# A change to a kernel

A Trainium2 kernel in Tile for eight cores. Each change is traced through the code before it is run; then its result is given, and at the end why.

## The inputs

From the reference program:

~~~python
D_MODEL = 1024
BATCH = 1
SEQ = 256
DEPTH = 2
N_RET_HEADS = 4
RET_QK_DIM = D_MODEL // N_RET_HEADS
RET_V_DIM = 2 * RET_QK_DIM
RET_QK_TOTAL = N_RET_HEADS * RET_QK_DIM
RET_V_TOTAL = N_RET_HEADS * RET_V_DIM
RET_IN_WIDTH = 2 * RET_QK_TOTAL + 2 * RET_V_TOTAL
RET_CHUNK = 128
ROPE_BASE = 10000.0
POOL_WINDOWS = (2, 4, 8, 16)
POOL_GROUPS = len(POOL_WINDOWS)
POOL_GROUP_WIDTH = D_MODEL // POOL_GROUPS
D_FF = ((8 * D_MODEL // 3 + 255) // 256) * 256
N_EXPERTS = 8
TOP_K = 2
D_FF_EXPERT = 7 * D_MODEL // 2
MOE_BLOCK = 256
N_MOD = 6
EPS = 1e-6
N_A = (DEPTH + 1) // 2
N_B = DEPTH // 2
kernel_name = 'hybrid_retention_pool_moe_adaln'
_drawn_inputs = setup_float32
def setup_float32(seed: int = 0) -> dict:
    key = jax.random.key(0)
    ks = jax.random.split(key, 24)
    f32 = jnp.float32
    nrm = lambda k, shape, s: jax.random.normal(k, shape, f32) * s
    D = D_MODEL
    return {
        'x': nrm(ks[0], (BATCH, SEQ, D), 1.0),
        'c': nrm(ks[1], (BATCH, D), 1.0),
        'ada_w': nrm(ks[2], (DEPTH, D, N_MOD * D), 0.5 * D ** -0.5),
        'ada_b': nrm(ks[3], (DEPTH, N_MOD * D), 0.01),
        'norm_gain': 1.0 + nrm(ks[4], (DEPTH, 2, D), 0.05),
        'ret_w_in': nrm(ks[5], (N_A, D, RET_IN_WIDTH), D ** -0.5),
        'ret_gn_gain': 1.0 + nrm(ks[6], (N_A, RET_V_TOTAL), 0.05),
        'ret_w_out': nrm(ks[7], (N_A, RET_V_TOTAL, D), RET_V_TOTAL ** -0.5),
        'ffn_w_gate': nrm(ks[8], (N_A, D, D_FF), D ** -0.5),
        'ffn_w_up': nrm(ks[9], (N_A, D, D_FF), D ** -0.5),
        'ffn_w_down': nrm(ks[10], (N_A, D_FF, D), D_FF ** -0.5),
        'pool_w': nrm(ks[11], (N_B, POOL_GROUPS, POOL_GROUP_WIDTH, POOL_GROUP_WIDTH), POOL_GROUP_WIDTH ** -0.5),
        'pool_b': nrm(ks[12], (N_B, POOL_GROUPS, POOL_GROUP_WIDTH), 0.01),
        'pool_scale': 1.0 + nrm(ks[13], (N_B, D), 0.1),
        'moe_router': nrm(ks[14], (N_B, D, N_EXPERTS), D ** -0.5),
        'moe_w_gate': nrm(ks[15], (N_B, N_EXPERTS, D, D_FF_EXPERT), D ** -0.5),
        'moe_w_up': nrm(ks[16], (N_B, N_EXPERTS, D, D_FF_EXPERT), D ** -0.5),
        'moe_w_down': nrm(ks[17], (N_B, N_EXPERTS, D_FF_EXPERT, D), D_FF_EXPERT ** -0.5),
        'final_norm_gain': 1.0 + nrm(ks[18], (D,), 0.05),
    }
def setup_float32(seed=0):
    import zlib
    import numpy as np
    out = dict(_drawn_inputs(seed))
    spreads = {}
    factors = {'ada_b': 3.062, 'ret_gn_gain': 5.315, 'pool_b': 23.048, 'pool_scale': 2.676}
    for name, (base, spread) in spreads.items():
        noise = np.random.default_rng([zlib.crc32(name.encode()), seed]).standard_normal(out[name].shape)
        drawn = base * np.exp(spread * noise) if base else spread * noise
        out[name] = __import__('jax').numpy.asarray(drawn.astype(out[name].dtype))
    for name, factor in factors.items():
        out[name] = (out[name] * factor).astype(out[name].dtype)
    return out
def setup_inputs():
    return {k: jnp.asarray(v).astype(jnp.bfloat16) for k, v in setup_float32(0).items()}
~~~

## The kernel

This version passes the check below. Parts that the changes do not touch are left out, as marked.

~~~python
import numpy as np
import ml_dtypes
import concourse.bass as bass
from concourse import mybir
A8 = ("core_a", "core_b", "hbm")
BF = mybir.dt.bfloat16
F32 = mybir.dt.float32
ALU = mybir.AluOpType
ACT = mybir.ActivationFunctionType
AX = mybir.AxisListType
G8 = [list(range(8))]
# ... lines 12 to 19 stand in the diff
        "ffn_w_up": (None, None, A8),
        "ffn_w_down": (None, A8, None),
        "pool_w": (None, ("core_a", "core_b"), None, "hbm"),
        "pool_b": (None, ("core_a", "core_b"), "hbm"),
        "pool_scale": (None, A8),
        "moe_router": (None, A8, None),
        "moe_w_gate": (None, A8, None, None),
        "moe_w_up": (None, A8, None, None),
        "moe_w_down": (None, A8, None, None),
    }
def _consts():
    bf = ml_dtypes.bfloat16
    half = 128
    inv = 10000.0 ** (-np.arange(half, dtype=np.float64) / half)
    ang = inv[:, None] * np.arange(256)[None, :]
    cs = np.concatenate([np.cos(ang), np.cos(ang), np.sin(ang), np.sin(ang)], axis=1)
    ident = np.eye(128)
    lstrict = np.triu(np.ones((128, 128)), 1)
    iota = np.tile(np.arange(128)[None, :], (128, 1))
    zsel = np.zeros((128, 240))
    for p in range(128):
        zsel[p, 112 + p % 16] = 1.0
    x3sel = np.zeros((128, 2, 64))
    for r in range(8):
        for a in range(16):
            x3sel[r * 16 + a, r % 2, (r // 2) * 16 + a] = 1.0
    x3w = np.zeros((128, 2, 192))
    x3w[:, :, 64:128] = x3sel
    qsum = np.zeros((128, 128))
    for p in range(128):
# ... lines 50 to 52 left out
    shared_a = np.concatenate([ident], axis=1)
    shared_b = cs
    shared_c = np.concatenate([lstrict, iota, zsel, x3w.reshape(128, 384), qsum], axis=1)
    t = np.arange(256)
    dec = np.zeros((4, 128, 2, 256))
    band = np.zeros((4, 128, 2, 256))
    for h in range(4):
        lg = np.log1p(-(2.0 ** (-5.0 - h)))
        w = (2, 4, 8, 16)[h]
        for j in range(256):
            d = np.where(t >= j, np.exp(lg * np.maximum(t - j, 0)), 0.0) / 16.0
            dec[h, j % 128, j // 128] = d
            b = np.where((t >= j) & (t - j < w), 1.0 / np.minimum(t + 1.0, w), 0.0)
            b[j] -= 1.0
            band[h, j % 128, j // 128] = b
    sel = np.zeros((8, 8, 128))
    oh = np.zeros((8, 128, 8))
    for k in range(8):
        for r in range(8):
            sel[k, r, :] = 1.0 if r // 2 == k // 2 else 0.0
        oh[k, :, k] = 1.0
    f = lambda a: np.ascontiguousarray(a.astype(bf))
    return dict(a=f(shared_a), b=f(shared_b), c=f(shared_c), dec=f(dec), band=f(band),
                sel=np.ascontiguousarray(sel.astype(np.float32)), oh=np.ascontiguousarray(oh.astype(np.float32)))
def kernel(tc, ins, outs):
    nc = tc.nc
    C = _consts()
    T = {k: nc.inline_tensor(v, name="cst_" + k) for k, v in C.items()}
    SYNC = mybir.DependencyInfo(mybir.DependencyClass.Sync, mybir.DependencyReason.DATA)
    pool = tc.sbuf_pool(name="main", bufs=1)
    with pool as P, tc.sbuf_pool(name="wts", bufs=18) as W, tc.psum_pool(name="ps", bufs=8) as PS:
        def blk():
            return W.tile([128, 4096], BF, tag="w8", name="w8")
        def bank(dtype=F32):
            return PS.tile([128, 512 if dtype == F32 else 1024], dtype, tag="b", name="bk")
        def mm(out, l, r, start, stop):
            nc.tensor.matmul(out, lhsT=l, rhs=r, start=start, stop=stop)
        pid = nc.sync.partition_id()
        hid = nc.sync.snap(pid // 2)
# ... lines 92 to 163 stand in the diff
        sload(band[:], T["band"][bass.ds(hid, 1)].rearrange("o p c f -> (o p) c f"))
        cc_ = P.tile([128, 1008], BF, name="cc_")
        sload(cc_[:], T["c"][:, :])
        lstrict, iota = cc_[:, 0:128], cc_[:, 128:256]
        zsel, qsum = cc_[:, 256:496], cc_[:, 880:1008]
        x3w = cc_[:, 496:880].rearrange("p (h f) -> p h f", h=2)
        oh = P.tile([128, 8], F32, name="oh")
        sload(oh[:], T["oh"][bass.ds(pid, 1)].rearrange("o p f -> (o p) f"))
        rw = P.tile([128, 8], BF, name="rw")
        sload(rw[:], ins["moe_router"][0])
        fgain = P.tile([128, 256], BF, name="fgain")
        fgn = ins["final_norm_gain"].rearrange("(q f) -> q f", q=4)
        for q in range(4):
            for c in range(2):
                sload(fgain[c * 64 + q * 16:c * 64 + q * 16 + 16], fgn[q:q + 1, :].broadcast_to([16, 256]))
        n_early = len(stream)
        WG = ins["moe_w_gate"][0, 0].rearrange("(kc p) f -> p kc f", p=128)
        WU = ins["moe_w_up"][0, 0].rearrange("(kc p) f -> p kc f", p=128)
        WD = ins["moe_w_down"][0, 0].rearrange("(b p) f -> p b f", p=128)
        NG = 7
# ... lines 184 to 194 stand in the diff
        ones8 = P.tile([8, 128], F32, name="ones8")
# ... lines 196 to 201 stand in the diff
        nc.tensor.transpose(tp[:, 0:8], cact[:], ident[0:8, 0:8])
# ... lines 203 to 229 stand in the diff
            with tc.collective(replica_groups=G8, shared_outs=outs_, sems=1) as cc:
                (r,) = cc.sems
                tot = 0
# ... lines 233 to 270 stand in the diff
                    mm(bb[:, b * 256:b * 256 + 256], w[:, kc, b * 128:b * 128 + 128], hn[:, kc, :], kc == 0, kc == 7)
# ... lines 272 to 279 stand in the diff
        vs = P.tile([128, 2, 256], BF, tag="t1", bufs=10, name="vs")
        nc.vector.tensor_copy(out=vs[:].rearrange("p a f -> p (a f)"), in_=bv[:])
        sg0 = P.tile([128, 2, 256], BF, tag="t1", bufs=10, name="sg0")
# ... lines 283 to 289 stand in the diff
        for z in range(2):
            nc.vector.tensor_mul(out=m1[:, z], in0=qk[:, z], in1=cs[:, 0:2])
            nc.vector.tensor_mul(out=m2[:, z], in0=qk[:, z], in1=cs[:, 2:4])
            nc.vector.tensor_sub(out=rq[:, z, 0], in0=m1[:, z, 0], in1=m2[:, z, 1])
            nc.vector.tensor_add(out=rq[:, z, 1], in0=m2[:, z, 0], in1=m1[:, z, 1])
        bs = bank()
        for d in range(2):
            mm(bs[:, 0:256], rq[:, 1, d, 0:128], rq[:, 0, d, :], d == 0, d == 1)
        for d in range(2):
            mm(bs[:, 256:384], rq[:, 1, d, 128:256], rq[:, 0, d, 128:256], d == 0, d == 1)
        pt = P.tile([128, 384], BF, name="pt")
        nc.vector.tensor_mul(out=pt[:, 0:256], in0=bs[:, 0:256], in1=dec[:, 0])
        nc.vector.tensor_mul(out=pt[:, 256:384], in0=bs[:, 256:384], in1=dec[:, 1, 128:256])
        bo = bank()
        for b in range(2):
            mm(bo[:, b * 256:b * 256 + 128], vs[:, 0, b * 128:b * 128 + 128], pt[:, 0:128], True, True)
            mm(bo[:, b * 256 + 128:b * 256 + 256], vs[:, 0, b * 128:b * 128 + 128], pt[:, 128:256], True, False)
            mm(bo[:, b * 256 + 128:b * 256 + 256], vs[:, 1, b * 128:b * 128 + 128], pt[:, 256:384], False, True)
        ob = P.tile([128, 512], BF, tag="t1", bufs=10, name="ob")
        nc.vector.tensor_copy(out=ob[:], in_=bo[:])
        osq = P.tile([128, 512], BF, tag="t1", bufs=10, name="osq")
        nc.scalar.activation(osq[:], bo[:], ACT.Square)
        bst = bank()
        for b in range(2):
            mm(bst[0:1, 0:256], ones[:, 0:1], ob[:, b * 256:b * 256 + 256], b == 0, b == 1)
        for b in range(2):
            mm(bst[0:1, 256:512], ones[:, 0:1], osq[:, b * 256:b * 256 + 256], b == 0, b == 1)
# ... lines 317 to 343 stand in the diff
                bb = bank()
                for b2 in range(2):
                    b = bp * 2 + b2
                    for i, (l, r) in enumerate(chunks):
                        mm(bb[:, b2 * 256:b2 * 256 + 256], l[:, b * 128:b * 128 + 128], r, i == 0, i == len(chunks) - 1)
                dst = part[:, bp * 2:bp * 2 + 2].rearrange("p a f -> p (a f)")
                if bp % 2 == 0:
# ... lines 351 to 368 stand in the diff
            for kc in range(8):
                mm(bb[0:fn, 0:256], fg[:, kc, f0:f0 + fn], hn2[:, kc, :], kc == 0, kc == 7)
            for kc in range(8):
                mm(bb[0:fn, 256:512], fu[:, kc, f0:f0 + fn], hn2[:, kc, :], kc == 0, kc == 7)
# ... lines 373 to 394 stand in the diff
                mm(bz[:, c * 128:c * 128 + 128], hp[:, kc, c * 128:c * 128 + 128], pw[:, kc, :], kc == 0, kc == 1)
        zt = P.tile([128, 256], BF, tag="thb", bufs=5, name="zt")
        nc.vector.tensor_copy(out=zt[:], in_=bz[:, 0:256])
        x2b = P.tile([128, 256], F32, tag="t1", bufs=10, name="x2b")
        nc.vector.tensor_scalar(out=x2b[:], in0=x2[:], scalar1=gb[:], scalar2=None, op0=ALU.add)
        by = bank()
        mm(by[:, 0:128], zt[:, 0:128], band[:, 0, 0:128], True, True)
        mm(by[:, 128:256], zt[:, 0:128], band[:, 0, 128:256], True, False)
        mm(by[:, 128:256], zt[:, 128:256], band[:, 1, 128:256], False, True)
# ... lines 404 to 425 stand in the diff
        nc.scalar.copy(out=x3b[:], in_=x3[:])
        bt = bank(BF)
        for c in range(2):
            nc.tensor.transpose(bt[:, c * 128:c * 128 + 128], u4b[:, c * 128:c * 128 + 128], ident[:])
        for c in range(2):
# ... lines 431 to 437 stand in the diff
            r0, r1, r2 = cc.sems
            i0 = cc.remote_dma_broadcast_einops(str_[:], stt[:], remote_sem=r0, repeat="R p f -> S p R f")
            i1 = cc.remote_dma_broadcast_einops(h4[:], utx[:, 0:2], remote_sem=r1, repeat="R p c f -> S p R c f")
            i2 = 0
            for c in range(2):
                i2 += cc.remote_dma_broadcast_einops(xr[:, c], utx[:, 2 + c], remote_sem=r2, rearrange="R (S a) f -> S (R a) f")
            cc.wait_inc(r0, i0, acquire=[str_[:]])
            cc.wait_inc(r1, i1, acquire=[h4[:]])
            cc.wait_inc(r2, i2, acquire=[xr[:]])
        sm = P.tile([128, 26], F32, name="sm")
        nc.vector.tensor_reduce(out=sm[:], in_=str_[:, :, 0:26].rearrange("p r f -> p f r"), axis=AX.X, op=ALU.add)
        sd4 = P.tile([128, 2], F32, name="sd4")
        nc.scalar.activation(sd4[:], sm[:, 16:18], ACT.Sqrt, bias=epst[:], scale=1.0 / 1024)
        rs4 = P.tile([128, 2], F32, name="rs4")
        nc.vector.reciprocal(out=rs4[:], in_=sd4[:])
        lg = P.tile([128, 2, 8], F32, name="lg")
        mx = P.tile([128, 2, 8], F32, name="mx")
        le = P.tile([128, 2], F32, name="le")
        lt = P.tile([128, 2, 8], F32, name="lt")
        for c in range(2):
            nc.vector.scalar_tensor_tensor(out=lg[:, c], in0=sm[:, c * 8:c * 8 + 8], scalar=rs4[:, c:c + 1], in1=sm[:, 18:26],
                                           op0=ALU.mult, op1=ALU.add)
            nc.vector.max(out=mx[:, c], in_=lg[:, c])
            nc.vector.tensor_mul(out=lt[:, c], in0=lg[:, c], in1=oh[:])
        nc.vector.tensor_reduce(out=le[:], in_=lt[:], axis=AX.X, op=ALU.add)
        mask = P.tile([128, 2], F32, name="mask")
        nc.vector.tensor_tensor(out=mask[:], in0=le[:], in1=mx[:, :, 1], op=ALU.is_ge)
        maskb = P.tile([128, 2], BF, name="maskb")
        nc.vector.tensor_copy(out=maskb[:], in_=mask[:])
        bp_ = bank()
        mm(bp_[:, 0:1], lstrict, maskb[:, 0:1], True, True)
        mm(bp_[:, 1:2], lstrict, maskb[:, 1:2], True, False)
        mm(bp_[:, 1:2], ones[:], maskb[:, 0:1], False, True)
        posm = P.tile([128, 2], F32, name="posm")
        big = P.tile([128, 2], F32, name="big")
        nc.vector.tensor_scalar(out=big[:], in0=mask[:], scalar1=-1000.0, scalar2=1000.0, op0=ALU.mult, op1=ALU.add)
        nc.vector.tensor_add(out=posm[:], in0=bp_[:, 0:2], in1=big[:])
        Gr = P.tile([128, 2, 128], BF, tag="thb", bufs=5, name="Gr")
        for c in range(2):
            nc.vector.tensor_scalar(out=Gr[:, c], in0=iota, scalar1=posm[:, c:c + 1], scalar2=rs4[:, c:c + 1],
                                    op0=ALU.is_equal, op1=ALU.mult)
        df = P.tile([128, 2], F32, name="df")
        nc.vector.tensor_sub(out=df[:], in0=mx[:, :, 0], in1=mx[:, :, 1])
        th = P.tile([128, 2], F32, name="th")
        nc.scalar.activation(th[:], df[:], ACT.Tanh, scale=0.5)
        ist = P.tile([128, 2], F32, name="ist")
        nc.vector.tensor_tensor(out=ist[:], in0=le[:], in1=mx[:, :, 0], op=ALU.is_ge)
        nc.vector.tensor_scalar(out=ist[:], in0=ist[:], scalar1=1.0, scalar2=-0.5, op0=ALU.mult, op1=ALU.add)
        gt = P.tile([128, 2], F32, name="gt")
        nc.vector.tensor_mul(out=gt[:], in0=ist[:], in1=th[:])
        nc.vector.tensor_scalar(out=gt[:], in0=gt[:], scalar1=0.5, scalar2=None, op0=ALU.add)
        Gg = P.tile([128, 2, 128], BF, tag="thb", bufs=5, name="Gg")
        for c in range(2):
            nc.vector.tensor_scalar(out=Gg[:, c], in0=iota, scalar1=posm[:, c:c + 1], scalar2=gt[:, c:c + 1],
                                    op0=ALU.is_equal, op1=ALU.mult)
        bh = [bank(), bank()]
        for r in range(8):
            for c in range(2):
                mm(bh[r // 4][:, (r % 4) * 128:(r % 4) * 128 + 128], h4[:, r, c, :], Gr[:, c], c == 0, c == 1)
        he = P.tile([128, 8, 128], BF, name="he")
# ... lines 498 to 506 stand in the diff
        GT = P.tile([128, 2, 128], BF, name="GT")
        nc.vector.tensor_copy(out=GT[:].rearrange("p c f -> p (c f)"), in_=btg[:, 0:256])
        g2bc = P.tile([128, 1024], F32, tag="ur", name="g2bc")
        for hh in range(2):
# ... lines 511 to 524 stand in the diff
                    for kc in range(8):
                        mm(bgt[:, b * 128:b * 128 + 128], tg[:, kc, b * 128:b * 128 + 128], he[:, kc], kc == 0, kc == 7)
                    for kc in range(8):
                        mm(but[:, b * 128:b * 128 + 128], tu[:, kc, b * 128:b * 128 + 128], he[:, kc], kc == 0, kc == 7)
                sl = P.tile([128, 512], F32, tag="t2", bufs=5, name="sl")
                nc.scalar.activation(sl[:], bgt[:], ACT.Silu)
                ac = P.tile([128, 512], BF, tag="t1", bufs=10, name="ac")
                nc.vector.tensor_mul(out=ac[:], in0=sl[:], in1=but[:])
                for b in range(4):
                    st_, sp_ = (g == 0 and b == 0), (g == NG - 1 and b == 3)
                    mm(by0[:], ac[:, b * 128:b * 128 + 128], td[:, b, 0:512], st_, sp_)
                    mm(by1[:], ac[:, b * 128:b * 128 + 128], td[:, b, 512:1024], st_, sp_)
            ys = P.tile([128, 1024], BF, tag="t2", bufs=5, name="ys")
            nc.vector.tensor_mul(out=ys[:, 0:512], in0=by0[:], in1=g2bc[:, 0:512])
            nc.vector.tensor_mul(out=ys[:, 512:1024], in0=by1[:], in1=g2bc[:, 512:1024])
            part = P.tile([128, 2, 1024], BF, tag="part", name="part")
            for c in range(2):
                for hh in range(2):
                    bb = bank()
                    mm(bb[:], GT[:, c], ys[:, hh * 512:hh * 512 + 512], True, True)
                    if hh == 0:
                        nc.vector.tensor_copy(out=part[:, c, 0:512], in_=bb[:])
                    else:
                        nc.scalar.copy(out=part[:, c, 512:1024], in_=bb[:])
            rec = P.tile([128, 2, 1024], BF, tag="rec", name="rec")
            exchange([(rec[:, c], part[:, c], "rearrange", "R (S a) f -> S (R a) f") for c in range(2)])
            bx = bank()
            for c in range(2):
                for q in range(4):
                    o = 112 - (c * 64 + q * 16)
                    mm(bx[:, 0:256], zsel[:, o:o + 128], rec[:, c, q * 256:q * 256 + 256], c == 0 and q == 0, False)
            for c in range(2):
                for hf in range(2):
                    o = 64 - c * 64
                    mm(bx[:, hf * 128:hf * 128 + 128], x3w[:, hf, o:o + 128], xr[:, c, :], False, c == 1 and hf == 1)
            fsq = P.tile([128, 256], F32, tag="t1", bufs=10, name="fsq")
            fss = P.tile([128, 1], F32, name="fss")
            nc.scalar.activation(fsq[:], bx[:, 0:256], ACT.Square, accum_out=fss[:])
            fsb = P.tile([128, 1], BF, name="fsb")
            nc.vector.tensor_copy(out=fsb[:], in_=fss[:])
            bf_ = bank()
            mm(bf_[:, 0:1], qsum, fsb[:], True, True)
            fsd = P.tile([128, 1], F32, name="fsd")
            nc.scalar.activation(fsd[:], bf_[:, 0:1], ACT.Sqrt, bias=epst[:], scale=1.0 / 1024)
            frs = P.tile([128, 1], F32, name="frs")
            nc.vector.reciprocal(out=frs[:], in_=fsd[:])
            fo = P.tile([128, 256], BF, tag="thb", bufs=5, name="fo")
            nc.vector.scalar_tensor_tensor(out=fo[:], in0=bx[:, 0:256], scalar=frs[:], in1=fgain[:], op0=ALU.mult, op1=ALU.mult)
            fr = P.tile([128, 8, 256], BF, tag="ur", name="fr")
            exchange([(fr[:], fo[:], "repeat", "R p f -> S p R f")])
# ... lines 575 to 579 left out
~~~

## The check

Each version is built for the chip and then run in the instruction-level simulator with its race detector on. The run must end, and the outputs must be finite and agree with the reference within bounds. A version can fail by a data race, a semaphore race, a deadlock, NaN or inf, wrong values, a read of memory that it has not written, or a refusal by the build. The simulator fills memory that was never written with NaN and refuses most reads of bytes that still belong to an earlier tile. Tile gives a tile its slot at its first write; tiles of one tag take their slots in the order in which the code first writes them, while other ready work may be reordered; a deadlock over slots is found when the kernel is built. The race detector takes semaphore waits and drains, with what follows from them, as order. Queue order serves between TensorE's matmuls and transposes, except in the row-tile case below; on another engine it does not order a compute instruction's write after an earlier compute instruction's read, whatever the distance. It also counts as data races, when nothing orders them, two engines on one PSUM bank and 32-partition quadrant, reads included; two matmuls from different row tiles of one tiling mode into one bank and quadrant; and two Pool instructions in which different Q7 cores both read or both write the same 16 partitions, the cores being counted from each operand's start partition. A wait on an engine's compute instruction covers its earlier compute instructions. Most reads of SBUF or PSUM bytes last written under another tensor's name are refused, padding included.

## Change 1, to the kernel above

~~~diff
--- before.py
+++ after.py
@@ -12,8 +12,6 @@
 EPS = 1e-6
 def input_shard_spec():
     return {
-        "x": (None, None, A8),
-        "norm_gain": (None, None, A8),
         "ret_gn_gain": (None, A8),
         "ret_w_out": (None, A8, None),
         "ffn_w_gate": (None, None, A8),
@@ -92,72 +90,78 @@
         pidv = nc.vector.partition_id()
         slot0 = nc.vector.snap((pidv // 2) * 2)
         pida = nc.scalar.partition_id()
+        c8 = P.tile([8, 128], BF, name="c8")
+        nc.scalar.dma_start(out=c8[:], in_=ins["c"].rearrange("o (a f) -> (o a) f", a=8))
         ident = P.tile([128, 128], BF, name="ident")
         nc.scalar.dma_start(out=ident[:], in_=T["a"][:, :])
-        c8 = P.tile([8, 128], BF, name="c8")
-        nc.scalar.dma_start(out=c8[:], in_=ins["c"].rearrange("o (a f) -> (o a) f", a=8))
+        rows = P.tile([128, 128], BF, name="rows")
+        nc.scalar.dma_start(out=rows[0:96], in_=ins["ada_b"].rearrange("l (m f) -> (l m) f", f=128))
+        nc.scalar.dma_start(out=rows[96:128], in_=ins["norm_gain"].rearrange("l j (s f) -> (l j s) f", f=128))
+        rows2 = P.tile([4, 128], BF, name="rows2")
+        nc.gpsimd.dma_start(out=rows2[0:2], in_=ins["ret_gn_gain"].rearrange("o (b f) -> (o b) f", b=2))
+        nc.gpsimd.dma_start(out=rows2[2:3], in_=ins["pool_b"].rearrange("o g f -> (o g) f"))
+        nc.gpsimd.dma_start(out=rows2[3:4], in_=ins["pool_scale"][:, :])
         xin = P.tile([128, 2, 128], BF, name="xin")
-        nc.gpsimd.dma_start(out=xin[:], in_=ins["x"][0].rearrange("(c p) f -> p c f", p=128))
-        rows = P.tile([32, 128], BF, name="rows")
-        ab = ins["ada_b"].rearrange("l (m s f) -> (l m) s f", m=6, s=8)
-        nc.vector.memset(rows[:], 0.0)
-        nc.scalar.dma_start(out=rows[0:12], in_=ab[:, bass.ds(pida, 1), :])
-        nc.scalar.dma_start(out=rows[12:16], in_=ins["norm_gain"].rearrange("l j f -> (l j) f"))
-        nc.gpsimd.dma_start(out=rows[16:18], in_=ins["ret_gn_gain"].rearrange("o (b f) -> (o b) f", b=2))
-        nc.gpsimd.dma_start(out=rows[18:19], in_=ins["pool_b"].rearrange("o g f -> (o g) f"))
-        nc.gpsimd.dma_start(out=rows[19:20], in_=ins["pool_scale"][:, :])
-        def ada_src(l, m0, m1):
-            return ins["ada_w"][l].rearrange("(kc p) (m s f) -> p kc m s f", p=128, m=6, s=8)[:, :, m0:m1, bass.ds(pid, 1), :]
-        aw = {}
         stream = []
+        DEPTH = 4
         def sload(out, in_):
             i = nc.sync.dma_start(out=out, in_=in_)
+            if len(stream) >= DEPTH:
+                tc.add_manual_dep(i.ins, stream[-DEPTH].ins.name, SYNC, reason="stream depth")
             stream.append(i)
             return i
         def part_(t, o, n, **kw):
             v = t[:, o:o + n]
             return v.rearrange("p (a f) -> p a f", **kw) if kw else v
-        def load_ada(t, o, l, m):
-            v = part_(t, o, 1024, a=8)
-            sload(v, ins["ada_w"][l].rearrange("(kc p) (m s f) -> p kc m s f", p=128, m=6, s=8)[:, :, m, bass.ds(pid, 1), :])
-            aw[l, m] = v
+        def kload(dst, src, pieces):
+            n = dst.shape[1]
+            st = n // pieces
+            for i in range(pieces):
+                sload(dst[:, i * st:(i + 1) * st], src[:, i * st:(i + 1) * st])
+        adv = [ins["ada_w"][l].rearrange("(kc p) f -> p kc f", p=128) for l in range(2)]
+        B0 = blk()
+        aA = part_(B0, 0, 2048, a=8)
+        kload(aA, adv[0][:, :, bass.ds(pid * 256, 256)], 2)
+        BX = blk()
+        xf = part_(BX, 0, 2048, a=2)
+        xsrc = ins["x"][0].rearrange("(c p) f -> p c f", p=128)
+        kload(xf, xsrc, 2)
+        xT = part_(BX, 2048, 2048, a=8)
         win = ins["ret_w_in"][0].rearrange("(kc p) f -> p kc f", p=128)
-        B0 = blk()
-        load_ada(B0, 0, 0, 0)
-        load_ada(B0, 1024, 0, 1)
         B1 = blk()
         wq, wk = part_(B1, 0, 2048, a=8), part_(B1, 2048, 2048, a=8)
-        sload(wq, win[:, :, bass.ds(hid * 256, 256)])
-        sload(wk, win[:, :, bass.ds(hid * 256 + 1024, 256)])
-        B2 = blk()
-        wv, wg = part_(B2, 0, 2048, a=8), part_(B2, 2048, 2048, a=8)
-        sload(wv, win[:, :, bass.ds(pid * 256 + 2048, 256)])
-        sload(wg, win[:, :, bass.ds(pid * 256 + 4096, 256)])
-        B8 = blk()
-        cs = part_(B8, 2048, 1024, a=4)
+        kload(wq, win[:, :, bass.ds(hid * 256, 256)], 2)
+        kload(wk, win[:, :, bass.ds(hid * 256 + 1024, 256)], 2)
+        cs = part_(B0, 2048, 1024, a=4)
         sload(cs, T["b"].rearrange("p (a f) -> p a f", a=4))
-        dec = part_(B8, 3072, 512, a=2)
+        dec = part_(B0, 3072, 512, a=2)
         sload(dec, T["dec"][bass.ds(hid, 1)].rearrange("o p c f -> (o p) c f"))
         sel = P.tile([8, 128], F32, name="sel")
         sload(sel[:], T["sel"][bass.ds(pid, 1)].rearrange("o p f -> (o p) f"))
+        B2 = blk()
+        wv, wg = part_(B2, 0, 2048, a=8), part_(B2, 2048, 2048, a=8)
+        kload(wv, win[:, :, bass.ds(pid * 256 + 2048, 256)], 2)
+        kload(wg, win[:, :, bass.ds(pid * 256 + 4096, 256)], 2)
         B3 = blk()
         wo = part_(B3, 0, 2048, a=2)
-        sload(wo, ins["ret_w_out"][0].rearrange("(c p) f -> p c f", p=128))
-        load_ada(B0, 2048, 0, 2)
-        load_ada(B0, 3072, 0, 3)
-        load_ada(B3, 2048, 0, 4)
-        load_ada(B3, 3072, 0, 5)
+        kload(wo, ins["ret_w_out"][0].rearrange("(c p) f -> p c f", p=128), 2)
+        sload(xin[:], xsrc[:, :, bass.ds(pid * 128, 128)])
+        BB = blk()
+        aB = part_(BB, 0, 4096, a=8)
+        kload(aB, adv[0][:, :, bass.ds(pid * 512 + 2048, 512)], 4)
         B4, B5, B6 = blk(), blk(), blk()
         fg = part_(B4, 0, 2816, a=8)
-        sload(fg, ins["ffn_w_gate"][0].rearrange("(kc p) f -> p kc f", p=128))
+        kload(fg, ins["ffn_w_gate"][0].rearrange("(kc p) f -> p kc f", p=128), 2)
         fu = part_(B5, 0, 2816, a=8)
-        sload(fu, ins["ffn_w_up"][0].rearrange("(kc p) f -> p kc f", p=128))
+        kload(fu, ins["ffn_w_up"][0].rearrange("(kc p) f -> p kc f", p=128), 2)
         fd = part_(B6, 0, 3072, a=3)
-        sload(fd[:, 0:2], ins["ffn_w_down"][0, 0:256].rearrange("(c p) f -> p c f", p=128))
+        kload(fd[:, 0:2], ins["ffn_w_down"][0, 0:256].rearrange("(c p) f -> p c f", p=128), 2)
         sload(fd[0:96, 2], ins["ffn_w_down"][0, 256:352])
-        B7 = blk()
-        for m in range(6):
-            load_ada(B7 if m < 4 else B8, (m % 4) * 1024, 1, m)
+        BC, BD = blk(), blk()
+        aC = part_(BC, 0, 4096, a=8)
+        kload(aC, adv[1][:, :, bass.ds(pid * 768, 512)], 4)
+        aD = part_(BD, 0, 2048, a=8)
+        kload(aD, adv[1][:, :, bass.ds(pid * 768 + 512, 256)], 2)
         pw = P.tile([128, 2, 128], BF, name="pw")
         sload(pw[:], ins["pool_w"][0, 0].rearrange("(c p) f -> p c f", p=128))
         band = P.tile([128, 2, 256], BF, name="band")
@@ -184,11 +188,9 @@
         moe_w = []
         def load_moe(g):
             tg, tu, td = (part_(blk(), 0, 4096, a=a) for a in (8, 8, 4))
-            for (t, s) in ((tg, WG), (tu, WU)):
-                for hf in range(2):
-                    sload(t[:, :, hf * 256:hf * 256 + 256], s[:, :, g * 512 + hf * 256:g * 512 + hf * 256 + 256])
-            for hf in range(2):
-                sload(td[:, hf * 2:hf * 2 + 2], WD[:, g * 4 + hf * 2:g * 4 + hf * 2 + 2, :])
+            kload(tg, WG[:, :, g * 512:g * 512 + 512], 4)
+            kload(tu, WU[:, :, g * 512:g * 512 + 512], 4)
+            kload(td, WD[:, g * 4:g * 4 + 4, :], 4)
             moe_w.append((tg, tu, td))
         ones = P.tile([128, 128], BF, name="ones")
         nc.vector.memset(ones[:], 1.0)
@@ -196,6 +198,8 @@
         nc.vector.memset(ones8[:], 1.0)
         epst = P.tile([128, 1], F32, name="epst")
         nc.vector.memset(epst[:], EPS)
+        for g in range(2):
+            load_moe(g)
         cact = P.tile([8, 128], BF, name="cact")
         nc.scalar.activation(cact[:], c8[:], ACT.Silu)
         tp = bank(BF)
@@ -203,27 +207,33 @@
         ccol = P.tile([128, 8], BF, name="ccol")
         nc.vector.tensor_copy(out=ccol[:], in_=tp[:, 0:8])
         tp2 = bank(BF)
-        nc.tensor.transpose(tp2[:, 0:32], rows[:], ident[0:32, 0:32])
-        cols = P.tile([128, 32], F32, name="cols")
-        nc.vector.tensor_copy(out=cols[:], in_=tp2[:, 0:32])
-        tp3 = bank(BF)
-        for c in range(2):
-            nc.tensor.transpose(tp3[:, c * 128:c * 128 + 128], xin[:, c, :], ident[:])
-        x0 = P.tile([128, 256], F32, tag="x", bufs=3, name="x0")
-        nc.vector.tensor_copy(out=x0[:], in_=tp3[:, 0:256])
-        mods = P.tile([128, 12], F32, name="mods")
-        def do_mod(l, ms):
+        nc.tensor.transpose(tp2[:, 0:128], rows[:], ident[:])
+        nc.tensor.transpose(tp2[:, 128:132], rows2[:], ident[0:4, 0:4])
+        cols = P.tile([128, 132], F32, name="cols")
+        nc.vector.tensor_copy(out=cols[:], in_=tp2[:, 0:132])
+        mods = P.tile([128, 12, 8], F32, name="mods")
+        modf = mods[:].rearrange("p m s -> p (m s)")
+        own = P.tile([128, 12], F32, name="own")
+        def mod_cols(ws, name):
             pm = bank()
-            for i, m in enumerate(ms):
-                for kc in range(8):
-                    mm(pm[:, i:i + 1], aw[l, m][:, kc, :], ccol[:, kc:kc + 1], kc == 0, kc == 7)
-            c0 = l * 6 + ms[0]
-            n = len(ms)
-            nc.vector.tensor_add(out=mods[:, c0:c0 + n], in0=pm[:, 0:n], in1=cols[:, c0:c0 + n])
+            i = 0
+            for w in ws:
+                for b in range(w.shape[2] // 128):
+                    for kc in range(8):
+                        mm(pm[:, i:i + 1], w[:, kc, b * 128:b * 128 + 128], ccol[:, kc:kc + 1], kc == 0, kc == 7)
+                    i += 1
+            t = P.tile([128, i], F32, name=name)
+            nc.vector.tensor_copy(out=t[:], in_=pm[:, 0:i])
+            r = P.tile([128, 8, i], F32, name=name + "r")
+            return t, r
+        def mod_finish(r, c0, n):
+            nc.vector.tensor_add(out=modf[:, c0:c0 + 8 * n], in0=r[:].rearrange("p r j -> p (r j)"), in1=cols[:, c0:c0 + 8 * n])
+            m0, m1 = c0 // 8, c0 // 8 + n
+            nc.vector.tensor_copy(out=own[:, m0:m1], in_=mods[:, m0:m1, bass.ds(pidv, 1)].rearrange("p m o -> p (m o)"))
         def acol(l, m, gi, name):
-            a = P.tile([128, 1], F32, name=name)
-            nc.vector.scalar_tensor_tensor(out=a[:], in0=mods[:, l * 6 + m:l * 6 + m + 1], scalar=1.0,
-                                           in1=cols[:, 12 + gi:13 + gi], op0=ALU.add, op1=ALU.mult)
+            a = P.tile([128, 8], F32, name=name)
+            nc.vector.scalar_tensor_tensor(out=a[:], in0=mods[:, l * 6 + m], scalar=1.0,
+                                           in1=cols[:, 96 + gi * 8:104 + gi * 8], op0=ALU.add, op1=ALU.mult)
             return a
         def exchange(items):
             outs_ = [d for d, _, _, _ in items]
@@ -233,38 +243,53 @@
                 for d, s, kind, pat in items:
                     tot += cc.remote_dma_broadcast_einops(d, s, remote_sem=r, **{kind: pat})
                 cc.wait_inc(r, tot, acquire=outs_)
-        def norm_send(xk, a, l, msh, tag):
-            u = P.tile([128, 258], BF, tag="un", bufs=2, name="u" + tag)
+        def norm_send(xk, xb, tag):
             sq = P.tile([128, 256], BF, tag="thb", bufs=5, name="sq" + tag)
             nc.scalar.activation(sq[:], xk[:], ACT.Square)
-            nc.vector.tensor_scalar(out=u[:, 0:256], in0=xk[:], scalar1=a[:], scalar2=None, op0=ALU.mult)
-            nc.vector.tensor_copy(out=u[:, 256:258], in_=mods[:, l * 6 + msh:l * 6 + msh + 1].broadcast_to([128, 2]))
             ps = bank()
             mm(ps[0:1, 0:256], ones[:, 0:1], sq[:], True, True)
             ss = P.tile([1, 256], F32, tag="t1", bufs=10, name="ss" + tag)
             nc.vector.tensor_copy(out=ss[:], in_=ps[0:1, 0:256])
-            ur = P.tile([128, 8, 258], BF, tag="ur", name="ur" + tag)
+            ur = P.tile([128, 8, 256], BF, tag="ur", name="ur" + tag)
             sr = P.tile([8, 256], F32, tag="t1", bufs=10, name="sr" + tag)
-            exchange([(sr[:], ss[:], "repeat", "R p f -> S (R p) f"),
-                      (ur[:], u[:], "repeat", "R p f -> S p R f")])
+            return ur, sr, [(ur[:], xb[:], "repeat", "R p f -> S p R f"),
+                            (sr[:], ss[:], "repeat", "R p f -> S (R p) f")]
+        def norm_stat(sr, tag):
             pb = bank()
             mm(pb[:, 0:256], ones8[:], sr[:], True, True)
             sd = P.tile([128, 256], F32, tag="t1", bufs=10, name="sd" + tag)
             nc.scalar.activation(sd[:], pb[:, 0:256], ACT.Sqrt, bias=epst[:], scale=1.0 / 1024)
             rs = P.tile([128, 256], F32, tag="t1", bufs=10, name="rs" + tag)
             nc.vector.reciprocal(out=rs[:], in_=sd[:])
-            return ur, rs
-        def norm_chunk(ur, rs, kc, hn, dst):
+            return rs
+        def norm_chunk(src, rs, out, a, sh):
             t = P.tile([128, 256], BF, tag="nt", bufs=4, name="nt")
-            nc.vector.tensor_mul(out=t[:], in0=ur[:, kc, 0:256], in1=rs[:])
-            nc.scalar.activation(hn[:, dst, :], t[:], ACT.Identity, bias=ur[:, kc, 256:257])
-        do_mod(0, [0, 1])
+            nc.vector.tensor_mul(out=t[:], in0=src, in1=rs[:])
+            nc.scalar.activation(out, t[:], ACT.Identity, scale=a, bias=sh)
+        ssq = P.tile([128, 2], F32, name="ssq")
+        sqx = P.tile([128, 2, 1024], BF, tag="hn", name="sqx")
+        for c in range(2):
+            nc.scalar.activation(sqx[:, c], xf[:, c], ACT.Square, accum_out=ssq[:, c:c + 1])
+        sdx = P.tile([128, 2], F32, name="sdx")
+        nc.scalar.activation(sdx[:], ssq[:], ACT.Sqrt, bias=epst[:], scale=1.0 / 1024)
+        rsx = P.tile([128, 2], F32, name="rsx")
+        nc.vector.reciprocal(out=rsx[:], in_=sdx[:])
+        mA, mAr = mod_cols([aA], "mA")
+        exchange([(mAr[:], mA[:], "repeat", "R p f -> S p R f")])
+        for c in range(2):
+            nc.vector.tensor_scalar(out=xf[:, c], in0=xf[:, c], scalar1=rsx[:, c:c + 1], scalar2=None, op0=ALU.mult)
+        hn = P.tile([128, 8, 256], BF, tag="hn", name="hn1")
+        mod_finish(mAr, 0, 2)
         a1 = acol(0, 1, 0, "a1")
-        ur, rs = norm_send(x0, a1, 0, 0, "n1")
-        hn = P.tile([128, 8, 256], BF, tag="hn", name="hn1")
+        for kp in range(4):
+            bx_ = bank(BF)
+            for k2 in range(2):
+                for c in range(2):
+                    nc.tensor.transpose(bx_[:, k2 * 256 + c * 128:k2 * 256 + c * 128 + 128], xf[:, c, (kp * 2 + k2) * 128:(kp * 2 + k2) * 128 + 128], ident[:])
+            kc = kp * 2
+            nc.vector.tensor_scalar(out=hn[:, kc], in0=bx_[:, 0:256], scalar1=a1[:, kc:kc + 1], scalar2=modf[:, kc:kc + 1], op0=ALU.mult, op1=ALU.add)
+            nc.scalar.activation(hn[:, kc + 1], bx_[:, 256:512], ACT.Identity, scale=a1[:, kc + 1:kc + 2], bias=modf[:, kc + 1:kc + 2])
         bq, bk_, bg, bv = bank(), bank(), bank(), bank()
-        for kc in range(8):
-            norm_chunk(ur, rs, kc, hn, kc)
         for (bb, w) in ((bq, wq), (bk_, wk), (bg, wg)):
             for b in range(2):
                 for kc in range(8):
@@ -272,8 +297,12 @@
         for c in range(2):
             for kc in range(8):
                 mm(bv[:, c * 256:c * 256 + 256], hn[:, kc, c * 128:c * 128 + 128], wv[:, kc, :], kc == 0, kc == 7)
-        do_mod(0, [2, 3, 4, 5])
-        a2 = acol(0, 4, 1, "a2")
+        mB, mBr = mod_cols([aB], "mB")
+        tp3 = bank(BF)
+        for c in range(2):
+            nc.tensor.transpose(tp3[:, c * 128:c * 128 + 128], xin[:, c, :], ident[:])
+        x0 = P.tile([128, 256], F32, tag="x", bufs=3, name="x0")
+        nc.vector.tensor_copy(out=x0[:], in_=tp3[:, 0:256])
         qk = P.tile([128, 2, 2, 256], BF, tag="t2", bufs=5, name="qk")
         nc.scalar.copy(out=qk[:, 0].rearrange("p a f -> p (a f)"), in_=bq[:])
         nc.scalar.copy(out=qk[:, 1].rearrange("p a f -> p (a f)"), in_=bk_[:])
@@ -283,7 +312,7 @@
         nc.scalar.activation(sg0[:].rearrange("p a f -> p (a f)"), bg[:], ACT.Silu)
         sg = P.tile([128, 2, 256], BF, tag="t1", bufs=10, name="sg")
         for b in range(2):
-            nc.vector.tensor_scalar(out=sg[:, b], in0=sg0[:, b], scalar1=cols[:, 16 + b:17 + b], scalar2=None, op0=ALU.mult)
+            nc.vector.tensor_scalar(out=sg[:, b], in0=sg0[:, b], scalar1=cols[:, 128 + b:129 + b], scalar2=None, op0=ALU.mult)
         m1 = P.tile([128, 2, 2, 256], BF, tag="t2", bufs=5, name="m1")
         m2 = P.tile([128, 2, 2, 256], BF, tag="t2", bufs=5, name="m2")
         rq = P.tile([128, 2, 2, 256], BF, tag="t2", bufs=5, name="rq")
@@ -317,27 +346,33 @@
         gst = P.tile([1, 512], F32, tag="t2", bufs=5, name="gst")
         nc.vector.tensor_copy(out=gst[:], in_=bst[0:1, :])
         gsr = P.tile([8, 512], F32, tag="t2", bufs=5, name="gsr")
-        exchange([(gsr[:], gst[:], "repeat", "R p f -> S (R p) f")])
+        t1 = P.tile([128, 2, 256], BF, tag="t1", bufs=10, name="t1_")
+        nc.vector.tensor_mul(out=t1[:].rearrange("p b f -> p (b f)"), in0=ob[:], in1=sg[:].rearrange("p b f -> p (b f)"))
+        exchange([(gsr[:], gst[:], "repeat", "R p f -> S (R p) f"),
+                  (mBr[:], mB[:], "repeat", "R p f -> S p R f")])
         bgs = bank()
         mm(bgs[:], sel[:], gsr[:], True, True)
-        mu = P.tile([128, 512], F32, tag="t2", bufs=5, name="mu")
-        nc.vector.tensor_scalar(out=mu[:], in0=bgs[:], scalar1=1.0 / 512, scalar2=None, op0=ALU.mult)
         mu2 = P.tile([128, 256], F32, tag="t1", bufs=10, name="mu2")
-        nc.vector.tensor_mul(out=mu2[:], in0=mu[:, 0:256], in1=mu[:, 0:256])
+        nc.scalar.activation(mu2[:], bgs[:, 0:256], ACT.Square, scale=1.0 / 512)
         var = P.tile([128, 256], F32, tag="t1", bufs=10, name="var")
-        nc.vector.tensor_sub(out=var[:], in0=mu[:, 256:512], in1=mu2[:])
+        nc.vector.scalar_tensor_tensor(out=var[:], in0=bgs[:, 256:512], scalar=1.0 / 512, in1=mu2[:], op0=ALU.mult, op1=ALU.subtract)
         nc.vector.tensor_scalar(out=var[:], in0=var[:], scalar1=0.0, scalar2=None, op0=ALU.max)
         gsd = P.tile([128, 256], F32, tag="t1", bufs=10, name="gsd")
         nc.scalar.activation(gsd[:], var[:], ACT.Sqrt, bias=epst[:], scale=1.0)
         grs = P.tile([128, 256], F32, tag="t1", bufs=10, name="grs")
         nc.vector.reciprocal(out=grs[:], in_=gsd[:])
+        murs = P.tile([128, 256], F32, tag="t1", bufs=10, name="murs")
+        nc.vector.scalar_tensor_tensor(out=murs[:], in0=bgs[:, 0:256], scalar=1.0 / 512, in1=grs[:], op0=ALU.mult, op1=ALU.mult)
         y = P.tile([128, 2, 256], BF, tag="t1", bufs=10, name="y")
         for b in range(2):
-            d1 = P.tile([128, 256], F32, tag="t1", bufs=10, name=f"d1{b}")
-            nc.vector.tensor_sub(out=d1[:], in0=ob[:, b * 256:b * 256 + 256], in1=mu[:, 0:256])
-            nc.vector.tensor_mul(out=d1[:], in0=d1[:], in1=grs[:])
-            nc.vector.tensor_mul(out=y[:, b], in0=d1[:], in1=sg[:, b])
-        def proj_rs(chunks, tag):
+            ya = P.tile([128, 256], BF, tag="nt", bufs=4, name="ya")
+            nc.vector.tensor_mul(out=ya[:], in0=t1[:, b], in1=grs[:])
+            yb = P.tile([128, 256], BF, tag="nt", bufs=4, name="yb")
+            nc.vector.tensor_mul(out=yb[:], in0=sg[:, b], in1=murs[:])
+            nc.vector.tensor_sub(out=y[:, b], in0=ya[:], in1=yb[:])
+        mod_finish(mBr, 16, 4)
+        a2 = acol(0, 4, 1, "a2")
+        def proj_rs(chunks, tag, extra=[]):
             part = P.tile([128, 8, 256], BF, tag="part", name="pa" + tag)
             rec = P.tile([128, 8, 256], BF, tag="rec", name="re" + tag)
             for bp in range(4):
@@ -351,18 +386,25 @@
                     nc.vector.tensor_copy(out=dst, in_=bb[:])
                 else:
                     nc.scalar.copy(out=dst, in_=bb[:])
-            exchange([(rec[:], part[:], "rearrange", "R p S f -> S p R f")])
+            exchange([(rec[:], part[:], "rearrange", "R p S f -> S p R f")] + extra)
             bb = bank()
             for r in range(8):
                 mm(bb[:, 0:256], ident[:], rec[:, r, :], r == 0, r == 7)
             return bb
         bb = proj_rs([(wo[:, 0], y[:, 0]), (wo[:, 1], y[:, 1])], "o")
-        x1 = P.tile([128, 256], F32, tag="x", bufs=3, name="x1")
-        nc.vector.scalar_tensor_tensor(out=x1[:], in0=bb[:, 0:256], scalar=mods[:, 2:3], in1=x0[:], op0=ALU.mult, op1=ALU.add)
-        ur, rs = norm_send(x1, a2, 0, 3, "n2")
+        def residual(bb, g, xo, name):
+            xb = P.tile([128, 256], BF, tag="un", bufs=2, name=name + "b")
+            nc.vector.scalar_tensor_tensor(out=xb[:], in0=bb[:, 0:256], scalar=g, in1=xo[:], op0=ALU.mult, op1=ALU.add)
+            xn = P.tile([128, 256], F32, tag="x", bufs=3, name=name)
+            nc.vector.scalar_tensor_tensor(out=xn[:], in0=bb[:, 0:256], scalar=g, in1=xo[:], op0=ALU.mult, op1=ALU.add)
+            return xb, xn
+        x1b, x1 = residual(bb, own[:, 2:3], x0, "x1")
+        ur, sr, ex = norm_send(x1, x1b, "n2")
+        exchange(ex)
+        rs = norm_stat(sr, "n2")
         hn2 = P.tile([128, 8, 256], BF, tag="hn", name="hn2")
         for kc in range(8):
-            norm_chunk(ur, rs, kc, hn2, kc)
+            norm_chunk(ur[:, kc, :], rs, hn2[:, kc, :], a2[:, kc:kc + 1], mods[:, 3, kc:kc + 1])
         act = P.tile([128, 3, 256], BF, name="fact")
         for b, (f0, fn) in enumerate(((0, 128), (128, 128), (256, 96))):
             bb = bank()
@@ -373,22 +415,29 @@
             st = P.tile([128, 256], F32, tag="t1", bufs=10, name="fst")
             nc.scalar.activation(st[0:fn], bb[0:fn, 0:256], ACT.Silu)
             nc.vector.tensor_mul(out=act[0:fn, b], in0=st[0:fn], in1=bb[0:fn, 256:512])
-        do_mod(1, [0, 1, 2, 3, 4, 5])
+        mC, mCr = mod_cols([aC, aD], "mC")
+        bb = proj_rs([(fd[:, 0], act[:, 0]), (fd[:, 1], act[:, 1]), (fd[0:96, 2], act[0:96, 2])], "f", [(mCr[:], mC[:], "repeat", "R p f -> S p R f")])
+        x2b_, x2 = residual(bb, own[:, 5:6], x1, "x2")
+        ur, sr, ex = norm_send(x2, x2b_, "n3")
+        exchange(ex)
+        mod_finish(mCr, 48, 6)
         a3 = acol(1, 1, 2, "a3")
         a4 = acol(1, 4, 3, "a4")
         gs = P.tile([128, 1], F32, name="gs")
-        nc.vector.tensor_mul(out=gs[:], in0=mods[:, 8:9], in1=cols[:, 19:20])
+        nc.vector.tensor_mul(out=gs[:], in0=own[:, 8:9], in1=cols[:, 131:132])
         gb = P.tile([128, 1], F32, name="gb")
-        nc.vector.tensor_mul(out=gb[:], in0=gs[:], in1=cols[:, 18:19])
-        bb = proj_rs([(fd[:, 0], act[:, 0]), (fd[:, 1], act[:, 1]), (fd[0:96, 2], act[0:96, 2])], "f")
-        x2 = P.tile([128, 256], F32, tag="x", bufs=3, name="x2")
-        nc.vector.scalar_tensor_tensor(out=x2[:], in0=bb[:, 0:256], scalar=mods[:, 5:6], in1=x1[:], op0=ALU.mult, op1=ALU.add)
-        ur, rs = norm_send(x2, a3, 1, 0, "n3")
+        nc.vector.tensor_mul(out=gb[:], in0=gs[:], in1=cols[:, 130:131])
+        a4o = P.tile([128, 1], F32, name="a4o")
+        nc.vector.tensor_copy(out=a4o[:], in_=a4[:, bass.ds(pidv, 1)])
+        ap3 = P.tile([128, 2, 2], F32, name="ap3")
+        nc.vector.tensor_copy(out=ap3[:, 0], in_=a3[:, bass.ds(slot0, 2)])
+        nc.vector.tensor_copy(out=ap3[:, 1], in_=mods[:, 6, bass.ds(slot0, 2)])
+        hs = P.tile([128, 2, 256], BF, name="hs")
+        nc.vector.tensor_copy(out=hs[:], in_=ur[:, bass.ds(slot0, 2), :])
+        rs = norm_stat(sr, "n3")
         hp = P.tile([128, 2, 256], BF, tag="t1", bufs=10, name="hp")
-        hs = P.tile([128, 2, 258], BF, name="hs")
-        nc.vector.tensor_copy(out=hs[:], in_=ur[:, bass.ds(slot0, 2), :])
-        for c in range(2):
-            norm_chunk(hs, rs, c, hp, c)
+        for c in range(2):
+            norm_chunk(hs[:, c, :], rs, hp[:, c, :], ap3[:, 0, c:c + 1], ap3[:, 1, c:c + 1])
         bz = bank()
         for c in range(2):
             for kc in range(2):
@@ -404,22 +453,20 @@
         x3 = P.tile([128, 256], F32, tag="x", bufs=3, name="x3")
         nc.vector.scalar_tensor_tensor(out=x3[:], in0=by[:, 0:256], scalar=gs[:], in1=x2b[:], op0=ALU.mult, op1=ALU.add)
         u4 = P.tile([128, 256], F32, tag="t1", bufs=10, name="u4")
-        nc.vector.tensor_scalar(out=u4[:], in0=x3[:], scalar1=a4[:], scalar2=None, op0=ALU.mult)
+        nc.vector.tensor_scalar(out=u4[:], in0=x3[:], scalar1=a4o[:], scalar2=None, op0=ALU.mult)
         sq4 = P.tile([128, 256], BF, tag="thb", bufs=5, name="sq4")
         nc.scalar.activation(sq4[:], x3[:], ACT.Square)
         rwf = P.tile([128, 8], F32, name="rwf")
         nc.vector.tensor_copy(out=rwf[:], in_=rw[:])
         shb = P.tile([128, 128], F32, tag="thb", bufs=5, name="shb")
-        nc.vector.tensor_copy(out=shb[:], in_=mods[:, 9:10].broadcast_to([128, 128]))
+        nc.vector.tensor_copy(out=shb[:], in_=own[:, 9:10].broadcast_to([128, 128]))
         bl = bank()
         for c in range(2):
             mm(bl[:, c * 8:c * 8 + 8], u4[:, c * 128:c * 128 + 128], rwf[:], True, True)
             mm(bl[:, 16 + c:17 + c], sq4[:, c * 128:c * 128 + 128], ones[:, 0:1], True, True)
         mm(bl[:, 18:26], shb[:], rwf[:], True, True)
-        stt = P.tile([128, 28], F32, name="stt")
+        stt = P.tile([128, 26], F32, name="stt")
         nc.vector.tensor_copy(out=stt[:, 0:26], in_=bl[:, 0:26])
-        nc.vector.tensor_copy(out=stt[:, 26:27], in_=mods[:, 9:10])
-        nc.vector.tensor_copy(out=stt[:, 27:28], in_=mods[:, 11:12])
         u4b = P.tile([128, 256], BF, tag="thb", bufs=5, name="u4b")
         nc.scalar.copy(out=u4b[:], in_=u4[:])
         x3b = P.tile([128, 256], BF, tag="thb", bufs=5, name="x3b")
@@ -431,7 +478,7 @@
             nc.tensor.transpose(bt[:, 256 + c * 128:256 + c * 128 + 128], x3b[:, c * 128:c * 128 + 128], ident[:])
         utx = P.tile([128, 4, 128], BF, tag="t1", bufs=10, name="utx")
         nc.vector.tensor_copy(out=utx[:].rearrange("p a f -> p (a f)"), in_=bt[:, 0:512])
-        str_ = P.tile([128, 8, 28], F32, name="str_")
+        str_ = P.tile([128, 8, 26], F32, name="str_")
         h4 = P.tile([128, 8, 2, 128], BF, tag="hn", name="h4")
         xr = P.tile([128, 2, 128], BF, name="xr")
         with tc.collective(replica_groups=G8, shared_outs=[str_[:], h4[:], xr[:]], sems=3) as cc:
@@ -498,9 +545,9 @@
         for r in range(8):
             src = bh[r // 4][:, (r % 4) * 128:(r % 4) * 128 + 128]
             if r % 2 == 0:
-                nc.vector.tensor_scalar(out=he[:, r], in0=src, scalar1=str_[:, r, 26:27], scalar2=None, op0=ALU.add)
+                nc.vector.tensor_scalar(out=he[:, r], in0=src, scalar1=mods[:, 9, r:r + 1], scalar2=None, op0=ALU.add)
             else:
-                nc.scalar.activation(he[:, r], src, ACT.Identity, bias=str_[:, r, 26:27])
+                nc.scalar.activation(he[:, r], src, ACT.Identity, bias=mods[:, 9, r:r + 1])
         btg = bank(BF)
         for c in range(2):
             nc.tensor.transpose(btg[:, c * 128:c * 128 + 128], Gg[:, c], ident[:])
@@ -511,14 +558,16 @@
             bgx = bank()
             for r4 in range(4):
                 dg = P.tile([128, 128], BF, tag="dg", bufs=2, name="dg")
-                nc.vector.tensor_scalar(out=dg[:], in0=ident[:], scalar1=str_[:, hh * 4 + r4, 27:28], scalar2=None, op0=ALU.mult)
+                nc.vector.tensor_scalar(out=dg[:], in0=ident[:], scalar1=mods[:, 11, hh * 4 + r4:hh * 4 + r4 + 1], scalar2=None, op0=ALU.mult)
                 mm(bgx[:, r4 * 128:r4 * 128 + 128], ones[:], dg[:], True, True)
             nc.scalar.copy(out=g2bc[:, hh * 512:hh * 512 + 512], in_=bgx[:])
-        for g in range(NG):
+        for g in range(2, 6):
             load_moe(g)
         if True:
             by0, by1 = bank(), bank()
             for g in range(NG):
+                if g == 1:
+                    load_moe(6)
                 tg, tu, td = moe_w[g]
                 bgt, but = bank(), bank()
                 for b in range(4):
~~~

### Trace

1. Hunks in order.
   - `x` and `norm_gain` leave the shard spec.
   - `rows` grows to 128 partitions, `rows2` [4,128] is new, and the memset goes.
   - `sload` gains a depth edge, and `kload` splits loads.
   - Weight blocks become B0, BX, B1, B2, B3, BB, B4, B5, B6, BC and BD.
   - `load_moe` is issued at three places.
   - `mods` becomes [128,12,8], with `own`, `mod_cols` and `mod_finish` new.
   - Norm 1 is computed locally from `xf`, through `sqx`, `ssq` and `bx_`.
   - Retention norm uses `t1_`, `murs`, `ya` and `yb`.
   - `norm_send` and `norm_chunk` change signatures, and `residual` and `norm_stat` are new.
   - `str_` and `stt` shrink to 26 columns.

2. Row indexing. `rows[0:96]` takes `"l (m f) -> (l m) f"`: 6144/128 = 48 rows per layer, so a row is l*48+m*8+s. `rows[96:128]` has 2*2*8 = 32 rows, at 96+gi*8+s. All 128 partitions are written, so dropping the memset exposes nothing. `rows2` rows 0-1, 2 and 3 come from three DMAs. After `transpose(tp2[:, 128:132], rows2[:], ident[0:4, 0:4])` they are cols 128-131. The readers use `cols[:, 128 + b:129 + b]`, `cols[:, 130:131]` and `cols[:, 131:132]`, which match.

3. The two transposes into `tp2` contract 128 and 4 rows. Is that a row-tile clash in one bank? They belong to different tiling modes, while the race rule names different row tiles of one mode; the four-row one starts at row 0. Four bf16 outputs are an even count from an aligned start, as the Trainium skill's PSUM page asks of 2-byte transposes. No clash follows from the rule.

4. Modulation layout. Core r loads columns `pid * 256`, that is blocks 2r and 2r+1. `mAr` is [p, R, j], flat 2r+j, added to cols[0:16]; this equals m*8+s for m = 0, 1. For mB, block 16+4r+j covers 16..47. For mC, `pid * 768` splits 512+256, giving j = 0..5 and block 48+6r+j up to 95. `mod_finish(mCr, 48, 6)` gives m0=6, m1=12. The layout agrees at first, middle and last core.

5. `own` is read from `mods[:, m0:m1, bass.ds(pidv, 1)].rearrange("p m o -> p (m o)")`. The merged dims have step 8 and a unit dim of step 1. Does the grouping accept that? A unit dim carries no stride, so the access is one step-8 run and is legal for VectorE. How the rearrange treats it is not printed; this stays a small build risk. `pidv` belongs to the vector engine, which issues the copy.

6. Norm 1. `ssq[:, c:c+1]` is filled for c=0,1 by `accum_out` in F32, before Sqrt reads it. The in-place scale of `xf` follows the Square read in the traced accesses, so Tile orders the pair with semaphores. `hn1` takes the one `hn` slot after `sqx`, which has no later reader. For kp=0: columns 0:256 go to kc=0, 256:512 to kc=1; for kp=3: kc=6 and 7. The scale is `a1[:, kc]` = (1+m1)*gain and the bias is `modf[:, kc]` = m0. VectorE and ScalarE both read `bx_`; it is one tensor, and Tile serialises same-bank pairs inside a tensor. Pointer scalars are [128,1] F32 in each case.

7. Weight slots: 18. Eleven blocks plus g0, g1 make 17. `for g in range(2, 6)` adds 12, reaching 29 and needing 11 releases; the eleven early blocks have all had their last readers by then (BC and BD in `mod_cols`, B6 in the "f" projection). `load_moe(6)` needs three more, traced at g==1 after g0's matmuls, and g0's three blocks supply them. Can the depth edge close a cycle? `add_manual_dep(i.ins, stream[-DEPTH].ins.name, ...)` makes load n wait for load n-4, always an earlier DMA on the same queue. Every slot wait points at earlier code, so there is no cycle.

8. PSUM, eight slots. At `mB`: bq, bk_, bg, bv and pm are five, tp3 six, bs seven. The copies free bq to bv without needing later banks.

9. Tags. `t1` order: vs, sg0, sg, ob, osq, t1_, mu2, var, gsd, grs, then murs as eleventh and y as twelfth on the slots of sg0, released after `sg`, and vs, released after `bo`. `t2`: qk, m1, m2, rq, gst, then gsr after qk's readers. `nt` holds ya, yb twice, four slots, each consumed by its `tensor_sub`. `x`: x3 follows x0, last read by `residual`. No later tile is needed to free an earlier one.

10. Space in bytes per partition, rounding small tiles to 32.
    - The tagged groups: 10240+10240+2560+3072+1024+4096+2048+4096+4096+4096+512 = 46080.
    - Constants and inputs with cols and mods: 8064.
    - pt, fact, hs, str_, stt, xr, he, GT: 7360.
    - Small tiles: 1856.
    - P is 63360, and W is 18*8192 = 147456, giving 210816 of about 208 KiB. It fits by about 2,000 on the printed tiles; lines 575-579 are left out.

11. Retention math. `mu2` = (sum/512)²; `var` = second sum/512 - mu2; `murs` = mean*grs. y = ob*sg*grs - sg*mean*grs, the old formula spread out. `mod_finish(mBr, 16, 4)` writes own[2:6] before `own[:, 2:3]` and `own[:, 5:6]` are read.

12. Exchanges. `extra` adds mCr; the wait value is the sum `tot` over items, and `acquire=outs_` covers each output. `sr` is acquired before `norm_stat`. `hs` is copied from `ur` after its exchange, and `g2bc` takes the `ur` slot only after that read. Buffers are the same on every core because the program is the same.

13. Layer 1 indices: ap3 uses a3 and `mods[:, 6, ...]` at slot0, slot0+1, matching hs. `a4o` and `own[:, 9:10]` replace the old own-core columns; `mods[:, 9, r]` and `mods[:, 11, ...]` replace `str_` columns 26 and 27. `sm` reads 0:26, the whole new row. `xT` is never accessed. The name "x2b" occurs on two tiles, as "nt" does on many, in different tags.

14. Weighing. No race, unwritten read, slot cycle or index error was found. What remains is possible build trouble: the unit-dim grouping and the margin of about 2,000 bytes. The riskiest new access is the in-flight remote write of mBr before its use; `cc.wait_inc(r, tot, acquire=outs_)` closes it. The forecast is a pass.

Verdict before the run: it passes the check (chance of passing: 77 in 100).

### Result

The version passed the check.

## Why change 1 passed

A near version deadlocked:

~~~text
concourse.bass_interp.DeadlockException: Deadlock detected!
Core 0, ins I-122, InstDMACopy from kernel.py::108 deadlocked waiting for instruction I-128, InstDMACopy from kernel.py::108 to complete in instruction I-122
Core 0, ins I-123, InstDMACopy from kernel.py::108 deadlocked waiting for instruction I-129, InstDMACopy from kernel.py::108 to complete in instruction I-123
Core 0, ins I-128, InstDMACopy from kernel.py::108 deadlocked waiting for instruction I-125, InstDMACopy from concourse/ker
~~~

From that version to this one:

~~~diff
--- before.py
+++ after.py
@@ -108,5 +108,5 @@
             i = nc.sync.dma_start(out=out, in_=in_)
             if len(stream) >= DEPTH:
-                tc.add_manual_dep(stream[-DEPTH].ins, i.ins.name, SYNC, reason="stream depth")
+                tc.add_manual_dep(i.ins, stream[-DEPTH].ins.name, SYNC, reason="stream depth")
             stream.append(i)
             return i
~~~

The riskiest new lines are the depth edges in `sload`. They tie each load of the stream to the one four places earlier (`DEPTH = 4`), all on the sync queue. In this version `tc.add_manual_dep(i.ins, stream[-DEPTH].ins.name, SYNC, ...)` makes the new load wait for the older one. Every edge then points backwards in issue order, so these edges alone close no cycle.

The near version swapped the two instructions, and the message has I-122 waiting for I-128 and I-123 for I-129, all from the line that issues `dma_start` in `sload`. So the first argument is the one that waits, and there an older load waited for a newer one. The weight blocks share one tag, and tiles of one tag take their slots in the order in which the code first writes them, so B1's first load comes behind BX's and BX's behind B0's; an older load that waits for a newer one then likely closes a cycle. The third pair of the message, I-128 waiting for I-125, is cut off and does not show its origin.

The rule that decides, that the first argument waits for the second, is pinned by the message; the backward direction comes from the code. The order of DMA completion within a queue is not relied on, since the edge is a synchronised one.

On a chip. No chip run of this version is shown, and a pass in the simulator leaves that open.

The trace in hindsight. The forecast was right. Step 7 decided it: "load n wait for load n-4, always an earlier DMA on the same queue" is the fact that the near version reversed. The recounts hold: 11 early blocks, 17 with two groups, 29 and then 32 over 18 slots; 63360 + 147456 = 210816 bytes, about 2,000 under the limit of about 208 KiB. Step 7 took the argument order for granted; the near version's message now supports it. The pass settles step 5's unit-dim grouping and step 10's margin for this build. Step 10 could not count the omitted lines and said so. Step 14 called mBr's arrival the riskiest access, while the neighbouring failure lay in the depth edges.

To carry over. When a change adds manual dependency edges between DMAs on one queue, check for the first pair which instruction waits and that the one it waits for is issued earlier.
